# Hybrid layer: differential attention beside a two-directional state-space scan

A Trainium2 kernel in Tile, and a series of changes to it. Each change is traced through the code, then its result is given.

The first part normalises 128-token chunks, projects them on TensorE with operands split into a high and a low part, and parks the results in DRAM tiles such as `xbc_d`, `z_d` and `kH_d`. `unit` issues one unit's matmuls, the first step of a queued fill, the stores that the previous unit deferred, the previous unit's evacuation `hold["ev"]`, and the rest of the fill. The state-space scan runs as such fills beside the projections. The attention part is a pipeline over `frame(i)`, which makes the scores of unit i while older units are combined, transposed and multiplied with V. Tagged pools hand out a fixed number of slots in first-write order, and generated waits order the engines over those slots and over the DRAM tiles.

## The inputs

The reference program's inputs, by name, type and shape:

~~~text
x_prompt: float32 [1, 128, 1024]
x_sample: float32 [1, 2048, 1024]
cache_k: float32 [1, 1, 256, 8, 128]
cache_v: float32 [1, 1, 256, 8, 128]
state_ssd: float32 [1, 1, 2, 16, 64, 64]
c: float32 [1, 1024]
c_ctx: float32 [1024]
w_mod: float32 [1, 1024, 3072]
b_mod: float32 [1, 3072]
norm_g: float32 [1, 1024]
w_in: float32 [1, 1024, 6688]
lambda_q1: float32 [1, 64]
lambda_k1: float32 [1, 64]
lambda_q2: float32 [1, 64]
lambda_k2: float32 [1, 64]
subln_g: float32 [1, 128]
conv_w: float32 [1, 3, 1536]
conv_b: float32 [1, 1536]
dt_bias: float32 [1, 2, 16]
A_log: float32 [1, 2, 16]
D_skip: float32 [1, 16]
ssd_norm_g: float32 [1, 1024]
w_out: float32 [1, 2048, 1024]
final_g: float32 [1024]
~~~

## The kernel

This version passes the check below. Parts that the changes do not touch are left out, as marked.

~~~python
import math
from collections import deque
from contextlib import ExitStack
import concourse.bass as bass
import concourse.tile as tile
from concourse import mybir
F32 = mybir.dt.float32
F32R = mybir.dt.float32r
BF16 = mybir.dt.bfloat16
AF = mybir.ActivationFunctionType
ALU = mybir.AluOpType
AX = mybir.AxisListType
PSUM = bass.MemoryType.PSUM
DRAM = bass.MemoryType.DRAM
P = 128
D = 1024
KT = D // P
SEQ = 128
LAT = 2048
T = SEQ + LAT
NCH = T // P
PAST = 256
NKEY = LAT + PAST
NH = 8
HS = 16
EPS = 1e-6
LAM_INIT = 0.8 - 0.6 * math.exp(0.0)
QK_SCALE = 0.125
C_Q, C_K, C_V, C_G, C_Z, C_X, C_DT = 0, 1024, 2048, 3072, 4096, 5120, 6656
HALVES = (
# ... lines 31 to 33 left out
R_C, R_CTX, R_NG, R_BM, R_SG, R_CW, R_CB, R_SUB, R_END = 0, 8, 16, 24, 48, 56, 92, 104, 105
SHUF = list(range(16, 32)) + list(range(16))
def body(tc, I, O):
# ... lines 37 to 40 left out
    dp = es.enter_context(tc.tile_pool(name="dram", bufs=1, space=DRAM))
    qH_d = dp.tile([NH, P, T], F32, name="qH_d")
    qL_d = dp.tile([NH, P, T], F32, name="qL_d")
    kH_d = dp.tile([NH, P, T + PAST], F32, name="kH_d")
    kL_d = dp.tile([NH, P, T + PAST], F32, name="kL_d")
    vH_d = dp.tile([T + PAST, D], F32, name="vH_d")
    vL_d = dp.tile([T + PAST, D], F32, name="vL_d")
    g_d = dp.tile([NH, P, T], F32, name="g_d")
    z_d = dp.tile([KT, P, T], F32, name="z_d")
    xbc_d = dp.tile([12, P, T], F32, name="xbc_d")
    xt_d = dp.tile([NCH, P, D], F32, name="xt_d")
    row_d = dp.tile([NCH, 32, P], F32, name="row_d")
    hf_d = dp.tile([NCH, 64, D], F32, name="hf_d")
    sb_d = dp.tile([NCH, 64, D], F32, name="sb_d")
    yH_d = dp.tile([KT, P, T], F32, name="yH_d")
    yL_d = dp.tile([KT, P, T], F32, name="yL_d")
    woH_d = dp.tile([16, P, D], F32, name="woH_d")
    woL_d = dp.tile([16, P, D], F32, name="woL_d")
    gate_d = dp.tile([2, D], F32, name="gate_d")
    att_d = dp.tile([NH, P, T], F32, name="att_d")
    rs_d = dp.tile([NCH, NH, P], F32, name="rs_d")
    cp = es.enter_context(tc.tile_pool(name="const", bufs=1))
    cst = cp.tile([P, 4 * P], F32, name="cst")
    load(out=cst, in_=I["cst"])
    ident, triu, tril, ones = (cst[:, i * P:(i + 1) * P] for i in range(4))
    eps_t = cp.tile([P, 1], F32, name="eps_t")
    nc.vector.memset(eps_t, EPS)
    prm = cp.tile([P, R_END], F32, name="prm")
    cond = cp.tile([P, 16], F32, name="cond")
    sc1 = cp.tile([P, KT, 2], F32, name="sc1")
    sh1 = cp.tile([P, KT, 2], F32, name="sh1")
    wsc = cp.tile([P, 16], F32, name="wsc")
    nlam = cp.tile([P, 1], F32, name="nlam")
    l1c = cp.tile([P, NCH, NH], F32, name="l1c")
    ssq = cp.tile([P, NCH, NH], F32, name="ssq")
    def x_of(c):
        return I["x_prompt"][0] if c == 0 else I["x_sample"][0, (c - 1) * P:c * P, :]
# ... lines 78 to 80 left out
    later = []
    hold = {"ev": None}
    def unit(pe, nfill=1):
        nonlocal later
        ev = pe()
        old, later = later, []
        its = [fills.popleft()() for _ in range(min(nfill, len(fills)))]
        its = [it for it in its if it is not None]
        for it in its:
            next(it, None)
        for f in old:
            f()
        if hold["ev"]:
            hold["ev"]()
        for it in its:
            for _ in it:
                pass
        hold["ev"] = ev
    def drain():
        nonlocal later
        if hold["ev"]:
            hold["ev"]()
            hold["ev"] = None
        old, later = later, []
        for f in old:
            f()
    def store(**kw):
        later.append(lambda: load(**kw))
    p1 = ExitStack()
    psA = p1.enter_context(tc.tile_pool(name="psA", bufs=3, space=PSUM))
    psB = p1.enter_context(tc.tile_pool(name="psB", bufs=1, space=PSUM))
    hp = p1.enter_context(tc.tile_pool(name="hp", bufs=3))
    xp = p1.enter_context(tc.tile_pool(name="xp", bufs=3))
    wp = p1.enter_context(tc.tile_pool(name="wp", bufs=2))
    dtp = p1.enter_context(tc.tile_pool(name="dtp", bufs=1))
    dt_all = dtp.tile([P, NCH, 32], F32, name="dt_all")
    a_all = dtp.tile([P, NCH, 32], F32, name="a_all")
    w_all = dtp.tile([P, NCH, 32], F32, name="w_all")
    dec_all = dtp.tile([P, NCH, 32], F32, name="dec_all")
    na_b = dtp.tile([P, NCH, 16], F32, name="na_b")
    dtb = dtp.tile([P, 32], F32, name="dtb")
    Ab = dtp.tile([P, 32], F32, name="Ab")
    dsk = dtp.tile([P, KT], F32, name="dsk")
    def bank(tag):
        return psB.tile([P, 512], F32, tag=tag, name=f"ps_{tag}", bufs=(1 if tag == "cb" else 2))
    hcur = {}
    xs_of = {}
    def prep_x(half, b):
        t0, n = HALVES[half][b]
        r = []
        for i in range(n // P):
            xt = xp.tile([P, D], F32, tag="x", name="xt")
            load(out=xt, in_=x_of(t0 // P + i))
            r.append(xt)
        xs_of[half, b] = r
    def scale_x(half, b):
        for xt in xs_of[half, b]:
            junk = xp.tile([P, D], BF16, tag="htmp", name="junk", bufs=2)
            st = xp.tile([P, 2], F32, tag="st", name="st", bufs=4)
            nc.scalar.activation(out=junk, in_=xt, func=AF.Square, accum_out=st[:, 0:1])
            nc.scalar.activation(out=st[:, 1:2], in_=st[:, 0:1], func=AF.Sqrt, scale=1.0 / D, bias=eps_t)
            nc.vector.reciprocal(out=st[:, 0:1], in_=st[:, 1:2])
            nc.gpsimd.tensor_scalar(out=xt, in0=xt, scalar1=st[:, 0:1], scalar2=1.0, op0=ALU.mult, op1=ALU.mult)
    def build_block(half, b):
        t0, n = HALVES[half][b]
        xts = xs_of.pop((half, b))
        hH = hp.tile([P, KT, 384], F32R, tag="hH", name=f"hH{half}{b}")
        hL = hp.tile([P, KT, 384], F32R, tag="hL", name=f"hL{half}{b}")
        segs = ((0, P, 1), (P, n, 0)) if t0 == 0 else ((0, n, 0),)
        for kt in range(KT):
# ... lines 151 to 153 left out
            tmp = xp.tile([P, 512], F32, tag="htmp", name="htmp", bufs=2)
            for s, e, j in segs:
                sc, sh = sc1[:, kt, j:j + 1], sh1[:, kt, j:j + 1]
                nc.scalar.activation(out=hH[:, kt, s:e], in_=ps[:, s:e], func=AF.Identity, scale=sc, bias=sh)
                nc.vector.tensor_scalar(out=tmp[:, s:e], in0=ps[:, s:e], scalar1=sc, scalar2=sh,
                                        op0=ALU.mult, op1=ALU.add)
            (nc.gpsimd if kt % 2 else nc.vector).tensor_tensor(
                out=hL[:, kt, :n], in0=tmp[:, :n], in1=hH[:, kt, :n].bitcast(F32), op=ALU.subtract)
        hcur[half, b] = (hH, hL)
    def qkgz_cols():
        r = [("z", i, C_Z + i * P) for i in range(8)]
        for h in range(8):
            r += [("k", h, C_K + h * P), ("q", h, C_Q + h * P)]
        return r + [("g", i, C_G + i * P) for i in range(8)]
# ... lines 168 to 170 left out
    def dma_w(i):
        if i < len(wseq) and i not in raws:
            raw = wp.tile([P, KT, P], F32, tag="wr", name="wr")
            load(out=raw, in_=w_in[:, :, wseq[i][2]:wseq[i][2] + P])
            raws[i] = raw
    def split_w(i):
        if i < len(wseq) and i not in wtiles:
            wH = wp.tile([P, KT, P], F32R, tag="wH", name="wH")
            wL = wp.tile([P, KT, P], F32R, tag="wL", name="wL")
            nc.scalar.copy(out=wH, in_=raws[i])
            nc.gpsimd.tensor_tensor(out=wL, in0=raws[i], in1=wH.bitcast(F32), op=ALU.subtract)
            wtiles[i] = (wH, wL)
    def proj(i, half, b):
# ... lines 184 to 186 left out
        ps = psA.tile([P, 512], F32, tag="acc", name="ps_p")
# ... lines 188 to 192 left out
    def advance(i, b):
        if b == 0:
            dma_w(i + 2)
        elif b == 1:
            split_w(i + 1)
    with tc.tile_pool(name="mod", bufs=1) as mp:
        rows = mp.tile([P, P], F32, name="rows")
        nc.gpsimd.memset(rows, 0.0)
        r1 = lambda ap: ap.rearrange("(r p) -> r p", p=P)
        load(out=rows[R_C:R_C + 8], in_=r1(I["c"][0]))
        load(out=rows[R_CTX:R_CTX + 8], in_=r1(I["c_ctx"]))
# ... lines 204 to 210 left out
        for g in range(4):
            wm = mp.tile([P, KT, 512], F32, tag="wm", name=f"wm{g}", bufs=4)
# ... lines 213 to 224 left out
        lv = mp.tile([P, 4, 64], F32, name="lv")
        for i, n in enumerate(("lambda_q1", "lambda_k1", "lambda_q2", "lambda_k2")):
            nc.scalar.dma_start(out=lv[:, i, :], in_=I[n].to_broadcast([P, 64]))
        lpr = mp.tile([P, 2, 64], F32, name="lpr")
        nc.vector.tensor_tensor(out=lpr, in0=lv[:, 0:4:2, :], in1=lv[:, 1:4:2, :], op=ALU.mult)
        lsm = mp.tile([P, 2], F32, name="lsm")
# ... lines 231 to 255 left out
    vp_cm = tc.tile_pool(name="vp", bufs=1)
    vp = vp_cm.__enter__()
    halo = vp.tile([P, 12, 2], F32, name="halo")
    vw = {}
    def v_load(half, g):
        n = 288 if g == 3 else 256
        raw = vp.tile([P, KT, 288], F32, tag="vr", name="vr", bufs=1)
        load(out=raw[:, :, :256], in_=w_in[:, :, C_V + g * 256:C_V + (g + 1) * 256])
        if g == 3:
            load(out=raw[:, :, 256:288], in_=w_in[:, :, C_DT:C_DT + 32])
        vw[half, g] = (raw, n)
    def v_split(half, g):
        raw, n = vw[half, g]
        wH = vp.tile([P, KT, 288], F32R, tag="vwH", name="vwH", bufs=2)
        wL = vp.tile([P, KT, 288], F32R, tag="vwL", name="vwL", bufs=2)
        nc.scalar.copy(out=wH[:, :, :n], in_=raw[:, :, :n])
        nc.vector.tensor_tensor(out=wL[:, :, :n], in0=raw[:, :, :n], in1=wH[:, :, :n].bitcast(F32),
                                op=ALU.subtract)
        vw[half, g] = (wH, wL, n)
    def v_unit(half, g, b, i, c):
# ... lines 276 to 278 left out
        ps = psA.tile([P, 512], F32, tag="acc", name="ps_v")
# ... lines 280 to 283 left out
        def ev():
            cs = slice(g * 256, (g + 1) * 256)
            vH = vp.tile([P, 256], F32R, tag="vH", name="vH", bufs=2)
            vL = vp.tile([P, 256], F32, tag="vL", name="vL", bufs=3)
# ... lines 288 to 291 left out
            if c == 0:
                vf = vp.tile([P, 256], F32, tag="vL", name="vf", bufs=3)
# ... lines 294 to 299 left out
    def x_unit(i, half, b):
        ct = wseq[i][1]
        t0, n = HALVES[half][b]
        if b == 0:
            craws[half] = vp.tile([P, 1156], F32, tag="craw", name="craw", bufs=2)
# ... lines 305 to 307 left out
        def ev():
# ... lines 309 to 327 left out
            acc = vp.tile([P, 1152], F32, tag="cacc", name="cacc", bufs=2)
# ... lines 329 to 335 left out
            if half == 0:
                store(out=xbc_d[ct, :, 0:P], in_=acc[:, 0:P])
                store(out=xbc_d[ct, :, P:1151], in_=acc[:, 129:1152])
            else:
                store(out=xbc_d[ct, :, 1151:T], in_=acc[:, 0:1025])
        return ev
    def wo_split(kt, q):
        cs = slice(q * 256, (q + 1) * 256)
        raw = vp.tile([P, 256], F32, tag="wo", name="wo", bufs=2)
# ... lines 345 to 348 left out
        oH = vp.tile([P, 256], F32R, tag="woH", name="woH", bufs=1)
        nc.scalar.copy(out=oH, in_=raw)
        nc.vector.tensor_tensor(out=raw, in0=raw, in1=oH.bitcast(F32), op=ALU.subtract)
        store(out=woH_d[kt, :, cs], in_=oH.bitcast(F32))
        store(out=woL_d[kt, :, cs], in_=raw)
    gacc = {}
    def gate_part(hf, kt):
        cs = slice(2 * D + hf * 512, 2 * D + hf * 512 + 512)
        wg = vp.tile([P, 512], F32, tag="wg", name="wg", bufs=2)
        load(out=wg, in_=w_mod[:, kt, cs])
        yield
        for j in range(2):
            if kt == 0:
                gacc[j] = vp.tile([P, 512], F32, tag=f"ga{j}", name="gacc", bufs=1)
                nc.vector.tensor_scalar(out=gacc[j], in0=wg, scalar1=cond[:, j * 8:j * 8 + 1], scalar2=None,
                                        op0=ALU.mult)
            else:
                nc.vector.scalar_tensor_tensor(out=gacc[j], in0=wg, scalar=cond[:, j * 8 + kt:j * 8 + kt + 1],
                                               in1=gacc[j], op0=ALU.mult, op1=ALU.add)
    def gate_sum(hf):
        yield
        for j in range(2):
            ps = bank("y")
            mm(ps, lhsT=ones, rhs=gacc[j], start=True, stop=True)
            gr = vp.tile([1, 512], F32, tag="gr", name="gr", bufs=1)
            load(out=gr, in_=I["b_mod"][:, 2 * D + hf * 512:2 * D + hf * 512 + 512])
            nc.vector.tensor_tensor(out=gr, in0=gr, in1=ps[0:1, :], op=ALU.add)
            load(out=gate_d[j:j + 1, hf * 512:(hf + 1) * 512], in_=gr)
    p1a = tc.manual_schedule()
    p1a.__enter__()
    gates = [g for hf in range(2) for g in [lambda hf=hf, kt=kt: gate_part(hf, kt) for kt in range(8)]
             + [lambda hf=hf: gate_sum(hf)]]
    fills.extend(gates)
    fills.extend([lambda kt=kt, q=q: wo_split(kt, q) for kt in range(16) for q in range(4)])
# ... lines 383 to 390 left out
    for half in range(2):
        chunks = [(b, i, (t0 // P) + i) for b, (t0, n) in enumerate(HALVES[half]) for i in range(n // P)]
        for g in range(4):
            for k, (b, i, c) in enumerate(chunks):
                if g == 0 and half == 0 and k in (1, 4):
                    bb = 1 if k == 1 else 2
                    build_block(0, bb)
                    if bb == 1:
                        prep_x(0, 2)
                        scale_x(0, 2)
                if g == 0 and half == 1 and k == 3:
                    build_block(1, 2)
                unit(lambda: v_unit(half, g, b, i, c), 0 if g == 0 and half == 0 else 1)
                if k == 1 and g < 3:
                    v_load(half, g + 1)
                if k == 5 and g < 3:
                    v_split(half, g + 1)
            if g == 3:
                split_w(wi)
        for ct in range(12):
            for b in range(3):
                unit(lambda: x_unit(wi, half, b), 1)
                if ct == 10 and half == 0 and b == 0:
                    prep_x(1, 0)
                if ct == 10 and half == 0 and b == 1:
                    scale_x(1, 0)
                if ct == 11 and half == 0 and b == 1:
                    build_block(1, 0)
                    prep_x(1, 1)
                    scale_x(1, 1)
                    v_load(1, 0)
                if ct == 11 and half == 0 and b == 2:
                    v_split(1, 0)
                    build_block(1, 1)
# ... lines 425 to 434 left out
    pb_cm = tc.tile_pool(name="pb", bufs=2, reuse_waits="tile")
    pb = pb_cm.__enter__()
    vc_cm = tc.tile_pool(name="vc", bufs=1, side="right", reuse_waits="tile")
    vc = vc_cm.__enter__()
    def cached_v(t):
        rt = slice(t * P, (t + 1) * P)
        cv = vc.tile([P, D], F32, tag="cv", name="cv", bufs=2)
        load(out=cv, in_=I["cache_v"][0, 0, rt].rearrange("t h d -> t (h d)"))
        yield
        cvH = vc.tile([P, D], F32R, tag="cvH", name="cvH", bufs=2)
# ... lines 445 to 448 left out
    def cached_k(t):
        rt = slice(t * P, (t + 1) * P)
        ck = vc.tile([P, D], F32, tag="cv", name="ck", bufs=2)
        load(out=ck, in_=I["cache_k"][0, 0, rt].rearrange("t h d -> t (h d)"))
        yield
        ckH = vc.tile([P, D], F32R, tag="cvH", name="ckH", bufs=2)
        ckL = vc.tile([P, D], F32, tag="cvL", name="ckL", bufs=1)
# ... lines 456 to 466 left out
    def dt_chain():
        t_a, t_b, t_c = (vc.tile([P, NCH, 32], F32, name=n, tag=n) for n in ("t_a", "t_b", "t_c"))
# ... lines 469 to 501 left out
    def dt_rows(c0):
# ... lines 503 to 507 left out
        rw = vc.tile([32, 512], F32, tag="rw", name="rw", bufs=2)
# ... lines 509 to 512 left out
    def ssd_states(sp):
        xbs, xks, bds, xws, hns = {}, {}, {}, {}, {}
        st = {}
        def init_state():
            s0 = sp.tile([P, KT, 2, 64], F32, tag="xb", name="s0", bufs=2)
# ... lines 518 to 520 left out
            hT = sp.tile([P, D], F32, tag="h", name="h_f", bufs=2)
# ... lines 522 to 529 left out
        def a0(c):
            xb = sp.tile([P, 10, P], F32, tag="xb", name="xb", bufs=2)
            load(out=xb, in_=xbc_d[0:10, :, c * P:(c + 1) * P].rearrange("f p t -> p f t"))
            xbs[c] = xb
        def a1(c):
            xb = xbs.pop(c)
            xk = sp.tile([P, D], F32, tag="xk", name="xk", bufs=2)
            bd = sp.tile([P, 4, 2, 64], F32, tag="bd", name="bd", bufs=2)
# ... lines 538 to 550 left out
        def a2(c):
            xk = xks.pop(c)
            r = []
            for g in range(4):
                xw = sp.tile([P, 2, 256], F32, tag="xw", name="xw", bufs=5)
# ... lines 556 to 562 left out
        def a3(c):
            bd, xw = bds.pop(c), xws.pop(c)
            h = st.get("h")
            hn = sp.tile([P, D], F32, tag="h", name="h_f", bufs=2) if c else None
            sb = sp.tile([P, D], F32, tag="sb", name="s_b", bufs=2)
# ... lines 568 to 587 left out
        def final0():
            yield
            sb = st["s0"]
            so = sp.tile([P, KT, P], F32, tag="xb", name="so", bufs=2)
# ... lines 592 to 597 left out
            for d in range(2):
                store(out=O["new_state"][0, 0, d].rearrange("(t e) p n -> (e p) t n", e=2),
                      in_=so[:, :, d * 64:(d + 1) * 64])
        def pipe(k):
            if 0 <= k - 3 < NCH:
                a3(k - 3)
            if 0 <= k - 1 < NCH:
                a1(k - 1)
            yield
            if 0 <= k - 2 < NCH:
                a2(k - 2)
            if 0 <= k < NCH:
                a0(k)
# ... lines 611 to 613 left out
    def ssd_outputs(sp):
        order = list(range(NCH - 1, -1, -1))
        G = [(c, g) for c in order for g in range(4)]
        W, CK = {}, {}
        hprev = {}
        fin = {}
        def loads(j):
# ... lines 621 to 623 left out
            if g == 0:
                k = CK[c] = {}
                k["bt"] = sp.tile([P, 2, P], F32, tag="bt", name="bt", bufs=2)
                load(out=k["bt"], in_=xbc_d[8:10, :, ts].rearrange("f p t -> p f t"))
                k["cd"] = sp.tile([P, 4, P], F32, tag="cd", name="cd", bufs=2)
# ... lines 629 to 632 left out
            for d in range(2):
                w[d] = sp.tile([P, 4, P], F32, tag=f"ar{d}", name=f"ar{d}", bufs=3 - d)
# ... lines 635 to 638 left out
            w["xk"] = sp.tile([P, 256], F32, tag="xk", name="xk2", bufs=3)
            load(out=w["xk"], in_=xt_d[c, :, gs])
            if c:
                w["hc"] = sp.tile([P, 256], F32, tag=f"hc{g}", name="hc", bufs=2)
# ... lines 643 to 645 left out
                else:
                    w["sv"] = sp.tile([P, 256], F32, tag="sv", name="sv", bufs=2)
                    load(out=w["sv"][64:128], in_=sb_d[c + 1, :, gs])
            w["xT"] = sp.tile([P, 2, P], F32, tag="xT", name="xT", bufs=4)
            load(out=w["xT"], in_=xbc_d[2 * g:2 * g + 2, :, ts].rearrange("f p t -> p f t"))
            w["zs"] = sp.tile([P, 2, P], F32, tag="zs", name="zs", bufs=4)
            load(out=w["zs"], in_=z_d[2 * g:2 * g + 2, :, ts].rearrange("f p t -> p f t"))
        def stage_a1(j):
            c, g = G[j]
            w, k = W[j], CK[c]
            hs = slice(g * 4, g * 4 + 4)
            hb = slice(16 + g * 4, 20 + g * 4)
            bc4 = lambda ap: ap.unsqueeze(2).to_broadcast([P, 4, P])
            w["df"] = sp.tile([P, 4, P], F32, tag="df", name="df", bufs=1)
            db = sp.tile([P, 4, P], F32, tag="db", name="db", bufs=1)
            nc.gpsimd.affine_select(out=w["df"], in_=bc4(dt_all[:, c, hs]), compare_op=ALU.is_ge, fill=0.0, base=0,
                                    pattern=[[0, 4], [1, P]], channel_multiplier=-1)
            nc.gpsimd.affine_select(out=db, in_=bc4(dt_all[:, c, hb]), compare_op=ALU.is_ge, fill=0.0, base=0,
                                    pattern=[[0, 4], [-1, P]], channel_multiplier=1)
            w["db"] = db
            if c:
                ea = w["ea"] = sp.tile([P, 4, P], F32, tag="ea", name="ea", bufs=2)
                nc.scalar.activation(out=ea[0:64], in_=w[0][0:64], func=AF.Exp)
                nc.scalar.activation(out=ea[64:128], in_=w[1][64:128], func=AF.Exp)
                nc.gpsimd.tensor_tensor(out=ea, in0=ea, in1=k["cd"][:, g].unsqueeze(1).to_broadcast([P, 4, P]),
                                        op=ALU.mult)
            nc.vector.tensor_tensor(out=w[0], in0=w[0], in1=bc4(a_all[:, c, hs]), op=ALU.subtract)
            for i in range(4):
                nc.scalar.activation(out=w[1][:, i], in_=w[1][:, i], func=AF.Identity,
                                     bias=na_b[:, c, g * 4 + i:g * 4 + i + 1])
            if c:
                if c < NCH - 1:
                    nc.gpsimd.tensor_tensor(
                        out=h64(w["hc"][64:128]), in0=h64(hprev[g][64:128]),
                        in1=dec_all[64:128, c + 1, hb].unsqueeze(2).to_broadcast([64, 4, 64]), op=ALU.mult)
                    nc.gpsimd.tensor_tensor(out=w["hc"][64:128], in0=w["hc"][64:128], in1=w["sv"][64:128], op=ALU.add)
                hprev[g] = w["hc"]
            nc.gpsimd.tensor_tensor(out=w["xT"], in0=w["xT"],
                                    in1=dsk[:, 2 * g:2 * g + 2].unsqueeze(2).to_broadcast([P, 2, P]), op=ALU.mult)
            o = (g % 2) * 64
            w["cb"] = bank("cb")
            mm(w["cb"][:, :P], lhsT=k["bt"][o:o + 64, g // 2, :], rhs=k["cd"][o:o + 64, g, :], start=True, stop=True)
        def stage_a2(j):
            w = W[j]
# ... lines 690 to 707 left out
        def stage_e(j):
            c, g = G[j]
            w = W.pop(j)
            y = sp.tile([P, 2, P], F32, tag="y", name="y", bufs=8)
# ... lines 712 to 717 left out
        def fin1(c):
            k = CK[c]
            k["yH"] = sp.tile([P, KT, P], F32R, tag="yH", name="yH", bufs=1)
            for g in range(4):
                nc.scalar.activation(out=k["yH"][:, 2 * g:2 * g + 2].bitcast(F32), in_=k["y"][g], func=AF.Square)
            k["sq"] = sp.tile([P, P], F32, tag="sq", name="sq", bufs=2)
            nc.vector.tensor_reduce(out=k["sq"], in_=k["yH"].bitcast(F32).rearrange("p f t -> p t f"), axis=AX.X,
                                    op=ALU.add)
        def fin2(c):
            k = CK[c]
            pn = bank("cb")
            mm(pn[:, :P], lhsT=ones, rhs=k["sq"], start=True, stop=True)
            nc.scalar.activation(out=k["sq"], in_=pn[:, :P], func=AF.Sqrt, scale=1.0 / D, bias=eps_t)
            nc.vector.reciprocal(out=k["sq"], in_=k["sq"])
# ... lines 732 to 766 left out
    def rope_load(half):
        t0 = HALVES[half][0][0]
        lo = max(t0 - SEQ, 0)
        rp = pb.tile([P, 2, 1024], F32, tag="rope", name="rope", bufs=1)
        for i, n in enumerate(("cos", "sin")):
            load(out=rp[:, i, :], in_=I[n][:, lo:lo + 1024])
        ropes[half] = (rp, lo)
    def out_split(dH, dL, h, t, n, src, sL, scale):
        sH = pb.tile([P, 384], F32R, tag="sH", name="sH", bufs=3)
        nc.scalar.activation(out=sH[:, :n], in_=src, func=AF.Copy, scale=scale)
        nc.vector.scalar_tensor_tensor(out=sL, in0=src, scalar=scale, in1=sH[:, :n].bitcast(F32),
                                       op0=ALU.mult, op1=ALU.subtract)
        store(out=dH[h, :, t:t + n], in_=sH[:, :n].bitcast(F32))
        store(out=dL[h, :, t:t + n], in_=sL)
    def b_unit(i, half, b):
# ... lines 782 to 785 left out
        if kind in "gz":
            def ev():
                so = pb.tile([P, 384], F32, tag="cc", name="so", bufs=4)
                nc.scalar.activation(out=so[:, :n], in_=ps[:, :n], func=AF.Silu)
                store(out=(g_d if kind == "g" else z_d)[h, :, t0:t0 + n], in_=so[:, :n])
# ... lines 791 to 793 left out
        def ev():
            rp, lo = ropes[half]
            s = 0
            if t0 == 0:
                s = P
                kl = pb.tile([P, 384], F32, tag="cc", name="kl", bufs=4)
# ... lines 800 to 808 left out
            shf = pb.tile([P, 384], F32, tag="shf", name="shf")
            nc.vector.stream_shuffle(out=shf[:, :m], in_=ps[:, s:n], mask=SHUF)
            cc = pb.tile([P, 384], F32, tag="cc", name="cc", bufs=4)
# ... lines 812 to 816 left out
    def run_fill(f):
        it = f()
        if it is not None:
            for _ in it:
                pass
    rope_load(1)
    pre = [lambda: dt_chain(), lambda: dt_sums()] + [lambda c0=c0: dt_rows(c0) for c0 in range(0, NCH, 4)]
    pre += [lambda t=t: cached_v(t) for t in range(2)] + [lambda t=t: cached_k(t) for t in range(2)]
    seqs = {1: [], 0: []}
    for half, base in ((1, 24), (0, 56)):
        for i in range(base, base + 32):
            for b in range(3):
                seqs[half].append((i, half, b))
    def run_units(us, fl, hooks=None):
        done = 0
        for k, u in enumerate(us):
# ... lines 833 to 838 left out
            unit(lambda: b_unit(*u), n)
            if hooks and k in hooks:
                hooks[k]()
    split_w(24)
    sB = seqs[1]
    run_units(sB[:11], pre)
    drain()
    vc_cm.__exit__(None, None, None)
    spA_cm = tc.tile_pool(name="spA", bufs=1, side="right", reuse_waits="tile")
    spA = spA_cm.__enter__()
# ... lines 849 to 851 left out
    drain()
    spA_cm.__exit__(None, None, None)
    spC_cm = tc.tile_pool(name="spC", bufs=1, side="right", reuse_waits="tile")
    spC = spC_cm.__enter__()
    sC = ssd_outputs(spC)
    nB = 32
    last = len(sB) - 41
    def h_pre():
        prep_x(0, 0)
    def h_scale():
        scale_x(0, 0)
    def h_b0():
        build_block(0, 0)
        prep_x(0, 1)
        scale_x(0, 1)
        rope_load(0)
    def h_b1():
        build_block(0, 1)
        prep_x(0, 2)
        scale_x(0, 2)
    run_units(sB[41:], sC[:nB], {last - 6: h_pre, last - 5: h_scale, last - 2: h_b0, last - 1: h_b1})
    sAh = seqs[0]
    hooks = {1: lambda: build_block(0, 2)}
    run_units(sAh[:24], [], hooks)
    n2 = 24 + 2 * (len(sC) - nB) if 24 + 2 * (len(sC) - nB) < 90 else 84
    run_units(sAh[24:n2], sC[nB:])
    drain()
    drain()
    spC_cm.__exit__(None, None, None)
    kvp_cm = tc.tile_pool(name="kvp", bufs=1, side="right", reuse_waits="tile")
    kvp = kvp_cm.__enter__()
    NG = NKEY // 768
    Kt, Vt = {}, {}
    def load_k(h, m, j):
        t = kvp.tile([P, 768], F32R, tag="K", name="K", bufs=9)
        for r, src in enumerate((kH_d, kL_d)):
            load(out=t[r * 64:r * 64 + 64].bitcast(F32),
                 in_=src[h, m * 64:m * 64 + 64, SEQ + j * 768:SEQ + (j + 1) * 768])
        Kt[h, m, j] = t
    def load_v(h, l, g):
        t = kvp.tile([P, 6, P], F32R, tag="V", name="V", bufs=8)
        src = (vH_d, vL_d)[l]
        load(out=t.bitcast(F32),
             in_=src[SEQ + g * 768:SEQ + (g + 1) * 768, h * P:(h + 1) * P].rearrange("(k p) d -> p k d", p=P))
        Vt[h, l, g] = t
    for m in range(2):
        for j in range(NG):
            load_k(0, m, j)
    for g in range(NG):
        for l in range(2):
            load_v(0, l, g)
    run_units(sAh[n2:], [])
    drain()
    drain()
    pb_cm.__exit__(None, None, None)
    p1.close()
    p2 = ExitStack()
    psS = p2.enter_context(tc.tile_pool(name="psS", bufs=2, space=PSUM, reuse_waits="tile"))
    psT = p2.enter_context(tc.tile_pool(name="psT", bufs=2, space=PSUM, reuse_waits="tile"))
    psO = p2.enter_context(tc.tile_pool(name="psO", bufs=1, space=PSUM, reuse_waits="tile"))
    sp2 = p2.enter_context(tc.tile_pool(name="sp2", bufs=2, reuse_waits="tile"))
    pq_t = psO.tile([P, 512], F32, tag="ssq", name="pq")
    class Obj:
        pass
    def load_q(h, t):
        qt = sp2.tile([P, 2, 2, 256], F32R, tag="q", name="q", bufs=2)
        for l, src in enumerate((qH_d, qL_d)):
            for r in range(2):
                load(out=qt[r * 64:r * 64 + 64, l].bitcast(F32),
                     in_=src[h, :, t:t + 256].rearrange("(m p) t -> p m t", p=64))
        return qt
    NU = NH * 16
    U, PR = {}, {}
    def get_pair(p):
        if p not in PR:
            pr = PR[p] = Obj()
            pr.h, pr.t = p // 8, SEQ + (p % 8) * 256
            pr.q = load_q(pr.h, pr.t)
        return PR[p]
    def get_unit(i):
        if i not in U:
            u = U[i] = Obj()
            u.pr = get_pair(i // 2)
            u.h, u.c, u.qo = i // 16, 1 + i % 16, (i % 2) * P
            u.S, u.mx = {}, sp2.tile([P, 2, 4], F32, tag="mx", name="mx", bufs=4)
            u.sm = sp2.tile([P, 4], F32, tag="sm", name="sm", bufs=4)
        return U[i]
    def s_chunk(i, k):
        u = get_unit(i)
        m, j = k // NG, k % NG
        if j == 0:
            u.S[m] = sp2.tile([P, NKEY], F32, tag=f"S{m}", name=f"S{m}", bufs=3)
        ps = psS.tile([P, 2, 512], F32, tag="S", name="ps_s")
        kt = Kt[u.h, m, j]
        for l in range(2):
            for a in range(2):
                mm(ps[:, a, :384], lhsT=u.pr.q[:, l, m, u.qo:u.qo + P], rhs=kt[:, a * 384:(a + 1) * 384],
                   start=l == 0, stop=l == 1)
        nc.vector.tensor_scalar(
            out=u.S[m][:, j * 768:(j + 1) * 768].rearrange("p (a b) -> p a b", a=2), in0=ps[:, :, :384],
            scalar1=1.0, scalar2=None, op0=ALU.mult, op1=ALU.max, accum_out=u.mx[:, m, j:j + 1])
    def s_exp(i, m):
        u = U[i]
        nc.vector.tensor_reduce(out=u.mx[:, m, 3:4], in_=u.mx[:, m, 0:NG], axis=AX.X, op=ALU.max, negate=True)
        l = l1c[:, u.c, u.h:u.h + 1] if m == 0 else u.sm[:, 0:1]
        nc.scalar.activation(out=u.S[m], in_=u.S[m], func=AF.Exp, bias=u.mx[:, m, 3:4], accum_out=l)
    def combine(i):
        u = U[i]
        nc.vector.reciprocal(out=u.sm[:, 1:2], in_=u.sm[:, 0:1])
        nc.vector.scalar_tensor_tensor(out=u.sm[:, 2:3], in0=l1c[:, u.c, u.h:u.h + 1], scalar=nlam,
                                       in1=u.sm[:, 1:2], op0=ALU.mult, op1=ALU.mult)
        for j in range(NG):
            sl = slice(j * 768, (j + 1) * 768)
            nc.gpsimd.tensor_scalar(out=u.S[1][:, sl], in0=u.S[1][:, sl], scalar1=u.sm[:, 2:3], scalar2=1.0,
                                    op0=ALU.mult, op1=ALU.mult)
            nc.gpsimd.tensor_tensor(out=u.S[0][:, sl], in0=u.S[0][:, sl], in1=u.S[1][:, sl], op=ALU.add)
    def t_high(i, t):
        u = U[i]
        if i % 2 == 0:
            if t == 0:
                u.pr.a = []
            u.pr.a.append((sp2.tile([P, 3, 256], F32R, tag="aH", name="aH", bufs=10),
                           sp2.tile([P, 3, 256], F32R, tag="aL", name="aL", bufs=10)))
        ps = psT.tile([P, 512], F32, tag="T", name="ps_t")
        for k in range(3):
            kt = t * 3 + k
            nc.tensor.transpose(ps[:, k * P:(k + 1) * P], u.S[0][:, kt * P:(kt + 1) * P], ident)
        src = ps[:, :384].rearrange("p (k q) -> p k q", q=P)
        u.pt = getattr(u, "pt", {})
        u.pt[t] = src
        nc.scalar.copy(out=u.pr.a[t][0][:, :, u.qo:u.qo + P], in_=src)
    def t_low(i, t):
        u = U[i]
        aH, aL = u.pr.a[t]
        sl = slice(u.qo, u.qo + P)
        nc.vector.tensor_tensor(out=aL[:, :, sl], in0=u.pt[t], in1=aH[:, :, sl].bitcast(F32), op=ALU.subtract)
    def av_kt(p, kt):
        pr = PR[p]
        if kt == 0:
            pr.o = psO.tile([P, 512], F32, tag="o", name="ps_o")
        aH, aL = pr.a[kt // 3]
        vH, vL = Vt[pr.h, 0, kt // 6], Vt[pr.h, 1, kt // 6]
        for n, (v, a) in enumerate(((vH, aH), (vH, aL), (vL, aH))):
            mm(pr.o[:, :256], lhsT=v[:, kt % 6, :], rhs=a[:, kt % 3, :], start=kt == 0 and n == 0,
               stop=kt == 17 and n == 2)
    def av_out(p):
        pr = PR[p]
        rw = sp2.tile([P, 256], F32, tag="rw", name="rw", bufs=2)
        nc.scalar.copy(out=rw, in_=pr.o[:, :256])
        pr.sq = sp2.tile([P, 256], F32, tag="sq", name="sq2", bufs=2)
        nc.scalar.activation(out=pr.sq, in_=pr.o[:, :256], func=AF.Square)
        store(out=att_d[pr.h, :, pr.t:pr.t + 256], in_=rw)
    def ssq_mm(h, c, sq):
        o = (h * NCH + c) * 2
        mm(pq_t[:, o:o + 2], lhsT=sq, rhs=ones[:, 0:2], start=True, stop=True)
    def av_ssq(p):
        pr = PR.pop(p)
        for i in range(2):
            ssq_mm(pr.h, pr.t // P + i, pr.sq[:, i * P:(i + 1) * P])
    pstate = {}
    def pr_load(r):
        st = pstate[r] = Obj()
        hs = slice(r * 4, r * 4 + 4)
        st.q = sp2.tile([P, 2, 2, 4, P], F32R, tag="qp", name="qp", bufs=1)
# ... lines 1016 to 1020 left out
        st.k = sp2.tile([P, 2, 4, P], F32R, tag="kp", name="kp", bufs=1)
# ... lines 1022 to 1025 left out
        st.v = sp2.tile([P, 2, 512], F32R, tag="vp", name="vp", bufs=1)
        for l, src in enumerate((vH_d, vL_d)):
            load(out=st.v[:, l].bitcast(F32), in_=src[0:P, r * 512:(r + 1) * 512])
    def pr_s(r):
        st = pstate[r]
        ps = psS.tile([P, 2, 512], F32, tag="S", name="ps_sp")
# ... lines 1032 to 1036 left out
        st.sm = sp2.tile([P, 4, 8], F32, tag="smp", name="smp", bufs=2)
        st.S = sp2.tile([P, 8, P], F32, tag="Sp", name="Sp", bufs=1)
# ... lines 1039 to 1054 left out
    def pr_t(r):
        st = pstate[r]
        ps = psT.tile([P, 512], F32, tag="T", name="ps_tp")
        for h in range(4):
            nc.tensor.transpose(ps[:, h * P:(h + 1) * P], st.S[:, h], ident)
        st.a = sp2.tile([P, 2, 512], F32R, tag="ap", name="ap", bufs=1)
        nc.scalar.copy(out=st.a[:, 0], in_=ps)
        nc.vector.tensor_tensor(out=st.a[:, 1], in0=ps, in1=st.a[:, 0].bitcast(F32), op=ALU.subtract)
    def pr_av(r):
        st = pstate[r]
        ps = psO.tile([P, 512], F32, tag="o", name="ps_op")
# ... lines 1066 to 1069 left out
        rw = sp2.tile([P, 512], F32, tag="Sp", name="rwp", bufs=1)
        nc.scalar.copy(out=rw, in_=ps)
        st.sq = sp2.tile([P, 512], F32, tag="kp", name="sqp", bufs=1)
        nc.scalar.activation(out=st.sq, in_=ps, func=AF.Square)
        store(out=att_d[r * 4:r * 4 + 4, :, 0:P].rearrange("h p t -> p h t"),
              in_=rw.rearrange("p (h t) -> p h t", t=P))
    def pr_ssq(r):
        st = pstate.pop(r)
        for h in range(4):
            ssq_mm(r * 4 + h, 0, st.sq[:, h * P:(h + 1) * P])
    extra = {}
    for r in range(2):
        o = r * 2
        extra.setdefault((o, 0), []).append(lambda r=r: pr_load(r))
        extra.setdefault((o, 3), []).append(lambda r=r: pr_s(r))
        extra.setdefault((o + 1, 0), []).append(lambda r=r: pr_c(r))
        extra.setdefault((o + 1, 3), []).append(lambda r=r: pr_t(r))
        extra.setdefault((o + 1, 4), []).append(lambda r=r: pr_av(r))
        extra.setdefault((o + 1, 5), []).append(lambda r=r: pr_ssq(r))
    def frame(i):
        nonlocal later
        live = i < NU
        if live:
            get_unit(i)
            if i % 2 == 1 and i + 1 < NU:
                get_pair((i + 1) // 2)
        ti = i - 2
        tl = 0 <= ti < NU
        ap = (i - 4) // 2 if i >= 4 else -1
        al = 0 <= ap < NU // 2
        ak = (i % 2) * 9
        for k in range(6):
            old, later = later, []
            if live:
                s_chunk(i, k)
            for f in extra.get((i, k), []):
                f()
            if al:
                for kt in range(ak + (k * 9) // 6, ak + ((k + 1) * 9) // 6):
                    av_kt(ap, kt)
            if k == 1 and i % 2 == 0 and 0 <= ap - 1 < NU // 2:
                av_ssq(ap - 1)
            if tl and k == 1:
                t_high(ti, 0)
                t_high(ti, 1)
            if k == 2:
                if live:
                    pass
                if tl:
                    t_low(ti, 0)
                    t_low(ti, 1)
                if live:
                    s_exp(i, 0)
                if 0 <= i - 1 < NU:
                    combine(i - 1)
            if tl and k == 3:
                t_high(ti, 2)
                t_high(ti, 3)
            if tl and k == 4:
                t_low(ti, 2)
                t_low(ti, 3)
                t_high(ti, 4)
                t_high(ti, 5)
            if k == 5:
                if tl:
                    t_low(ti, 4)
                    t_low(ti, 5)
                if live:
                    s_exp(i, 1)
                if al and i % 2 == 1:
                    av_out(ap)
            for f in old:
                f()
            if live:
                h, r = i // 16, i % 16
                if r == 15 and h + 1 < NH and k >= 1 and k <= 3:
                    load_k(h + 1, 1, k - 1)
                if r == 5 and h + 1 < NH and k < 3:
                    load_k(h + 1, 0, k)
                if r == 6 and h + 1 < NH and k < 2:
                    load_v(h + 1, k, 0)
            j = i - 16
            if j >= 0 and j % 16 == 2 and j // 16 + 1 < NH and k == 4:
                load_v(j // 16 + 1, 0, 1)
                load_v(j // 16 + 1, 1, 1)
            if j >= 0 and j % 16 == 3 and j // 16 + 1 < NH and k == 2:
                load_v(j // 16 + 1, 0, 2)
                load_v(j // 16 + 1, 1, 2)
        if i - 3 in U:
            U.pop(i - 3)
    for i in range(NU + 6):
        frame(i)
    if (NU // 2 - 1) in PR:
        av_ssq(NU // 2 - 1)
    drain()
    drain()
    nc.vector.tensor_copy(out=ssq.rearrange("p c h -> p h c"),
                          in_=pq_t[:, :NH * NCH * 2].rearrange("p (h c two) -> p h c two", h=NH, two=2)[:, :, :, 0])
    nc.vector.tensor_tensor(out=l1c, in0=l1c, in1=l1c, op=ALU.mult)
    nc.vector.tensor_scalar(out=l1c, in0=l1c, scalar1=EPS, scalar2=None, op0=ALU.mult)
    nc.vector.scalar_tensor_tensor(out=ssq, in0=ssq, scalar=1.0 / P, in1=l1c, op0=ALU.mult, op1=ALU.add)
    nc.scalar.activation(out=ssq, in_=ssq, func=AF.Sqrt)
    nc.vector.reciprocal(out=ssq, in_=ssq)
    sv = ssq.rearrange("p c h -> p (c h)")
    pr_ = psS.tile([P, 2, 512], F32, tag="S", name="ps_r")
    nc.tensor.transpose(pr_[:, 0, :P], sv[:, 0:P], ident)
    nc.tensor.transpose(pr_[:8, 1, :P], sv[:, P:P + 8], ident)
    rr = sp2.tile([P, 2, P], F32, tag="rw", name="rr", bufs=2)
# ... lines 1178 to 1182 left out
    p2.close()
    kvp_cm.__exit__(None, None, None)
    psF = es.enter_context(tc.tile_pool(name="psF", bufs=8, space=PSUM, reuse_waits="tile"))
    p3 = es.enter_context(tc.tile_pool(name="p3", bufs=1, reuse_waits="tile"))
    wos = {}
    KORD = list(range(8, 16)) + list(range(8))
    cats, prep, gts = {}, {}, {}
    def load_wo(kt):
        ws = []
        for l, src in enumerate((woH_d, woL_d)):
            wt = p3.tile([P, D], F32R, name=f"wo{l}_{kt}")
            load(out=wt.bitcast(F32), in_=src[kt])
            ws.append(wt)
        wos[kt] = ws
    def load_y(c):
        ts = slice(c * P, (c + 1) * P)
        for l, src in enumerate((yH_d, yL_d)):
            ct = p3.tile([P, KT, P], F32R, tag=f"c{l}", name=f"c{l}", bufs=3)
            load(out=ct.bitcast(F32), in_=src[:, :, ts].rearrange("f p t -> p f t"))
            cats[c, 1, l] = ct
    def load_a(c):
        ts = slice(c * P, (c + 1) * P)
        raw = p3.tile([P, KT, P], F32, tag="raw", name="raw", bufs=1)
        load(out=raw, in_=att_d[:, :, ts].rearrange("f p t -> p f t"))
        rb = p3.tile([P, KT, P], F32, tag="rb", name="rb", bufs=1)
        load(out=rb, in_=rs_d[c].unsqueeze(0).to_broadcast([P, KT, P]))
        ga = p3.tile([P, KT, P], F32, tag="ga", name="ga", bufs=1)
        load(out=ga, in_=g_d[:, :, ts].rearrange("f p t -> p f t"))
        prep[c] = (raw, rb, ga)
    def make_a(c):
        raw, rb, ga = prep.pop(c)
        nc.gpsimd.tensor_tensor(out=rb, in0=rb, in1=ga, op=ALU.mult)
        nc.vector.tensor_tensor(out=raw, in0=raw, in1=rb, op=ALU.mult)
        aH = p3.tile([P, KT, P], F32R, tag="a0", name="a0", bufs=1)
        aL = p3.tile([P, KT, P], F32R, tag="a1", name="a1", bufs=1)
        nc.scalar.copy(out=aH, in_=raw)
        nc.vector.tensor_tensor(out=aL, in0=raw, in1=aH.bitcast(F32), op=ALU.subtract)
        cats[c, 0, 0], cats[c, 0, 1] = aH, aL
    psf = {}
    def mms(c, kt):
        if c not in psf:
            psf[c] = [psF.tile([P, 512], F32, tag="F", name="ps_f") for _ in range(2)]
# ... lines 1225 to 1230 left out
    def load_x3(c):
        xr = p3.tile([P, D], F32, tag="xr", name="xr", bufs=1)
        load(out=xr, in_=x_of(c))
        if c < 2:
            gt = p3.tile([P, D], F32, tag="gt", name="gt", bufs=1)
            load(out=gt, in_=gate_d[1 - c:2 - c, :].to_broadcast([P, D]))
            gts["t"] = gt
        gts[c] = (xr, gts["t"])
    def finish_out(c):
        xr, gt = gts.pop(c)
        ps = psf.pop(c)
        o = p3.tile([P, D], F32, tag="o", name="o", bufs=2)
# ... lines 1243 to 1246 left out
        st = p3.tile([P, 2], F32, tag="st", name="st3", bufs=2)
# ... lines 1248 to 1258 left out
    fg = p3.tile([P, D], F32, name="fg")
# ... lines 1260 to 1286 left out
_INS = ["x_prompt", "x_sample", "cache_k", "cache_v", "state_ssd", "c", "c_ctx", "w_mod", "b_mod", "norm_g",
        "w_in", "lambda_q1", "lambda_k1", "lambda_q2", "lambda_k2", "subln_g", "conv_w", "conv_b", "dt_bias",
        "A_log", "D_skip", "ssd_norm_g", "w_out", "final_g"]
_OUTS = [("y_prompt", (1, SEQ, D)), ("y_sample", (1, LAT, D)), ("new_k", (1, 1, SEQ, NH, P)),
# ... lines 1291 to 1304 left out
def kernel(**inputs):
# ... lines 1306 to 1312 left out
    for n, a in given.items():
        a = np.ascontiguousarray(a)
        arrays[f"in_{n}"] = a
        I[n] = nc.dram_tensor(f"in_{n}", a.shape, mybir.dt.from_np(a.dtype), kind="ExternalInput").ap()
    for n, s in _OUTS:
        O[n] = nc.dram_tensor(f"out_{n}", s, F32, kind="ExternalOutput").ap()
# ... lines 1319 to 1323 left out
~~~

## The check

Each version is built for the chip and then run in the instruction-level simulator with its race detector on. The run must end, and the outputs must be finite and agree with the reference within bounds. A version can fail by a data race (a PSUM bank conflict among them), a semaphore race, a deadlock, NaN or inf, wrong values, a read of memory that it has not written, or a refusal by the build. The simulator fills memory that was never written with NaN and refuses most reads of bytes that still belong to an earlier tile. Tile gives a tile its slot at its first write; tiles of one tag take their slots in the order in which the code first writes them, while other ready work may be reordered; a deadlock over slots is found when the kernel is built.

## Change 1, to the kernel above

~~~diff
--- before.py
+++ after.py
@@ -921,6 +921,7 @@
                      in_=src[h, :, t:t + 256].rearrange("(m p) t -> p m t", p=64))
         return qt
     NU = NH * 16
+    AVN = (1, 1, 1, 1, 0, 1, 2)
     U, PR = {}, {}
     def get_pair(p):
         if p not in PR:
@@ -950,9 +951,12 @@
         nc.vector.tensor_scalar(
             out=u.S[m][:, j * 768:(j + 1) * 768].rearrange("p (a b) -> p a b", a=2), in0=ps[:, :, :384],
             scalar1=1.0, scalar2=None, op0=ALU.mult, op1=ALU.max, accum_out=u.mx[:, m, j:j + 1])
+    def s_max(i):
+        u = U[i]
+        for m in range(2):
+            nc.vector.tensor_reduce(out=u.mx[:, m, 3:4], in_=u.mx[:, m, 0:NG], axis=AX.X, op=ALU.max, negate=True)
     def s_exp(i, m):
         u = U[i]
-        nc.vector.tensor_reduce(out=u.mx[:, m, 3:4], in_=u.mx[:, m, 0:NG], axis=AX.X, op=ALU.max, negate=True)
         l = l1c[:, u.c, u.h:u.h + 1] if m == 0 else u.sm[:, 0:1]
         nc.scalar.activation(out=u.S[m], in_=u.S[m], func=AF.Exp, bias=u.mx[:, m, 3:4], accum_out=l)
     def combine(i):
@@ -1095,49 +1099,28 @@
                 get_pair((i + 1) // 2)
         ti = i - 2
         tl = 0 <= ti < NU
+        xl = 0 <= i - 1 < NU
         ap = (i - 4) // 2 if i >= 4 else -1
         al = 0 <= ap < NU // 2
-        ak = (i % 2) * 9
-        for k in range(6):
+        ak = iter(range((i % 2) * 9, (i % 2) * 9 + 9))
+        def av(n):
+            if al:
+                for _ in range(n):
+                    kt = next(ak, None)
+                    if kt is not None:
+                        av_kt(ap, kt)
+        for k in range(5):
             old, later = later, []
             if live:
                 s_chunk(i, k)
             for f in extra.get((i, k), []):
                 f()
-            if al:
-                for kt in range(ak + (k * 9) // 6, ak + ((k + 1) * 9) // 6):
-                    av_kt(ap, kt)
+            if xl and k == 0:
+                s_exp(i - 1, 0)
+                s_exp(i - 1, 1)
+            av(AVN[k])
             if k == 1 and i % 2 == 0 and 0 <= ap - 1 < NU // 2:
                 av_ssq(ap - 1)
-            if tl and k == 1:
-                t_high(ti, 0)
-                t_high(ti, 1)
-            if k == 2:
-                if live:
-                    pass
-                if tl:
-                    t_low(ti, 0)
-                    t_low(ti, 1)
-                if live:
-                    s_exp(i, 0)
-                if 0 <= i - 1 < NU:
-                    combine(i - 1)
-            if tl and k == 3:
-                t_high(ti, 2)
-                t_high(ti, 3)
-            if tl and k == 4:
-                t_low(ti, 2)
-                t_low(ti, 3)
-                t_high(ti, 4)
-                t_high(ti, 5)
-            if k == 5:
-                if tl:
-                    t_low(ti, 4)
-                    t_low(ti, 5)
-                if live:
-                    s_exp(i, 1)
-                if al and i % 2 == 1:
-                    av_out(ap)
             for f in old:
                 f()
             if live:
@@ -1149,12 +1132,43 @@
                 if r == 6 and h + 1 < NH and k < 2:
                     load_v(h + 1, k, 0)
             j = i - 16
-            if j >= 0 and j % 16 == 2 and j // 16 + 1 < NH and k == 4:
+            if j >= 0 and j % 16 == 3 and j // 16 + 1 < NH and k == 2:
                 load_v(j // 16 + 1, 0, 1)
                 load_v(j // 16 + 1, 1, 1)
-            if j >= 0 and j % 16 == 3 and j // 16 + 1 < NH and k == 2:
-                load_v(j // 16 + 1, 0, 2)
-                load_v(j // 16 + 1, 1, 2)
+        if tl:
+            t_high(ti, 0)
+            t_high(ti, 1)
+        if live:
+            s_chunk(i, 5)
+        for f in extra.get((i, 5), []):
+            f()
+        av(AVN[5])
+        if tl:
+            t_low(ti, 0)
+            t_low(ti, 1)
+            t_high(ti, 2)
+            t_high(ti, 3)
+        if xl:
+            combine(i - 1)
+        av(AVN[6])
+        if tl:
+            t_low(ti, 2)
+            t_low(ti, 3)
+        av(9)
+        if tl:
+            t_high(ti, 4)
+            t_high(ti, 5)
+        if al and i % 2 == 1:
+            av_out(ap)
+        if tl:
+            t_low(ti, 4)
+            t_low(ti, 5)
+        if live:
+            s_max(i)
+        j = i - 16
+        if j >= 0 and j % 16 == 3 and j // 16 + 1 < NH:
+            load_v(j // 16 + 1, 0, 2)
+            load_v(j // 16 + 1, 1, 2)
         if i - 3 in U:
             U.pop(i - 3)
     for i in range(NU + 6):
~~~

The change reorders the attention frame: s_max comes late in its unit's frame, s_exp runs one frame later, and the av_kt, t_high, t_low and load_v calls move. Two things are to be checked: whether each S0 tile has passed s_exp and combine before t_high reads it, and whether each load_v follows the last av_kt on the V slot it reuses and precedes the first av_kt needing its data.

Frame u runs `s_chunk(u, 0)` to `s_chunk(u, 5)` and calls `s_max(u)` after them, when all six partial maxima are written. Frame u+1 calls `s_exp(u, 0)` and `s_exp(u, 1)` at k = 0 and `combine(u)` after the loop. `t_high(u, 0)` to `t_high(u, 5)` come in frame u+2, since `ti = i - 2`. The three S0 slots suffice: unit u+3 first writes in frame u+3. The transposes read finished tiles.

`av` issues 1+1+1+1+0+1+2 = 7 steps and `av(9)` the last two, nine per frame. Head h's last pair runs kt 0 to 8 in frame 16h+18 and kt 9 to 17 in frame 16h+19. With eight V slots, group 1 of head h+1 takes the slots of head h's group 0, read last at kt 5 of frame 16h+18; its load is in frame 16h+19 at `k == 2`.

Group 2 takes group 1's slots after `av(9)` of frame 16h+19, behind kt 11. Head h+1 first needs them at kt 6 of frame 16h+20 and kt 12 of frame 16h+21, so both loads sit between. The ten `aH` and ten `aL` slots suffice too: in an even frame tiles 4 and 5 of the new pair take the slots of tiles 0 and 1 of the pair before, and `t_high(ti, 4)` stands after `av(9)`, behind kt 0 to 8.

Verdict: it passes the check.

Result: the version passed the check.

## Change 2, to the kernel above

This one passes the check and is taken as given; a later change starts from it.

~~~diff
--- before.py
+++ after.py
@@ -636,7 +636,7 @@
                      in_=row_d[c, d * 16 + g * 4:d * 16 + g * 4 + 4, :].rearrange(
                          "h t -> (h t)").unsqueeze(0).to_broadcast([P, 512]))
             gs = slice(g * 256, (g + 1) * 256)
-            w["xk"] = sp.tile([P, 256], F32, tag="xk", name="xk2", bufs=3)
+            w["xk"] = sp.tile([P, 256], F32, tag="xk", name="xk2", bufs=4)
             load(out=w["xk"], in_=xt_d[c, :, gs])
             if c:
                 w["hc"] = sp.tile([P, 256], F32, tag=f"hc{g}", name="hc", bufs=2)
~~~

## Change 3, to the kernel above

~~~diff
--- before.py
+++ after.py
@@ -151,7 +151,7 @@
             ps = bank("tr")
             for i in range(n // P):
                 nc.tensor.transpose(ps[:, i * P:(i + 1) * P], xts[i][:, kt * P:(kt + 1) * P], ident)
-            tmp = xp.tile([P, 512], F32, tag="htmp", name="htmp", bufs=2)
+            tmp = xp.tile([P, 384], F32, tag="htmp", name="htmp", bufs=2)
             for s, e, j in segs:
                 sc, sh = sc1[:, kt, j:j + 1], sh1[:, kt, j:j + 1]
                 nc.scalar.activation(out=hH[:, kt, s:e], in_=ps[:, s:e], func=AF.Identity, scale=sc, bias=sh)
~~~

The change narrows the tile tmp in build_block, under the tag htmp, from 512 to 384 F32 columns. Two things are to be checked: whether every slice tmp[:, s:e] and tmp[:, :n] stays within 384 columns for all blocks in HALVES, and whether the htmp slots remain large enough for junk, the D-column BF16 tile that scale_x allocates under the same tag.

`build_block` uses `tmp` in two places: `out=tmp[:, s:e]` inside the loop over `segs`, and `in0=tmp[:, :n]` in the subtraction. The segments are `((0, P, 1), (P, n, 0))` or `((0, n, 0),)`, so e never exceeds n, and together they write columns 0 to n - 1 without a gap. The statements beside them write `hH[:, kt, s:e]` and `hL[:, kt, :n]`, and both of those tiles are `[P, KT, 384]`. So n is bounded by 384 for every block, and the narrower `tmp` holds every slice; nothing beyond column n - 1 is read.

`junk` has D = 1024 columns of BF16, 1024 × 2 = 2048 bytes per partition. `tmp` had 512 × 4 = 2048 bytes and now has 384 × 4 = 1536. Slots of one tag take the size of the tag's largest tile, which stays 2048 bytes because of `junk`. The two `htmp` slots keep their size, `junk` fits exactly, and the order in which `junk` and `tmp` are first written is untouched.

Verdict: it passes the check.

Result: the version passed the check.

## Change 4, on top of change 2

~~~diff
--- before.py
+++ after.py
@@ -370,10 +370,10 @@
         for j in range(2):
             ps = bank("y")
             mm(ps, lhsT=ones, rhs=gacc[j], start=True, stop=True)
-            gr = vp.tile([1, 512], F32, tag="gr", name="gr", bufs=1)
+            gr = vp.tile([1, 512], F32, tag="wg", name="gr", bufs=2)
             load(out=gr, in_=I["b_mod"][:, 2 * D + hf * 512:2 * D + hf * 512 + 512])
             nc.vector.tensor_tensor(out=gr, in0=gr, in1=ps[0:1, :], op=ALU.add)
-            load(out=gate_d[j:j + 1, hf * 512:(hf + 1) * 512], in_=gr)
+            store(out=gate_d[j:j + 1, hf * 512:(hf + 1) * 512], in_=gr)
     p1a = tc.manual_schedule()
     p1a.__enter__()
     gates = [g for hf in range(2) for g in [lambda hf=hf, kt=kt: gate_part(hf, kt) for kt in range(8)]
~~~

The change moves gr in gate_sum to the tag wg with two slots and writes gate_d through store instead of an immediate load. Two things are to be checked: whether both rows of gate_d are written before load_x3 reads them, and whether the deferred stores of gr are issued before the next gate_part first writes a wg tile into a slot gr holds.

`gate_sum(hf)` makes one store per j, so two calls make four, covering both rows and both halves of `gate_d`. `load_x3` reads `gate_d[1 - c:2 - c, :]` into pool `p3`, opened after the whole attention part and several `drain()` calls. The rows precede their readers in the code.

Tag `wg` has two slots. In the unit that takes `gate_sum(0)`, the closing `for _ in it:` writes two `gr` tiles, filling both, and puts their two stores into `later`. The next unit takes `gate_part` for hf = 1, kt = 0. Its `next(it, None)` runs `load(out=wg, in_=w_mod[:, kt, cs])` before `for f in old:` issues the `gr` stores.

This stretch keeps its written order under `tc.manual_schedule()`, and `store` issues through the same `load`. The Trainium skill, page "DMA: Bandwidth & Descriptors", says a DMA's semaphore wait happens on the issuing sequencer before dispatch. The `wg` load, third tile for two slots, waits for a `gr` slot; that slot waits for its store; the store stands behind the load.

Verdict: it deadlocks.

Result: the version deadlocked.

~~~text
DeadlockException: Deadlock detected!
Tile wg_1234 (needed by I-1235, InstDMACopy from kernel.py::358) is waiting for a slot of tag 'wg' (without tag= or offset=, a tile's tag is its name) of pool 'vp' (bufs=2); all of that tag's slots are held by gr_1201, gr_1206.
Tile vH_1277 (needed by I-1279, InstTensorCopy from kernel.py::288) is waiting for a slot of tag 'vH' (without tag= or offset=, a tile's tag is its name) of pool 'vp' (bufs=2); all of that tag's slots are held by vH_1195, vH_1240.
Tile ps_v_1324 (needed by I-1325, InstMatmult from kernel.py::281) is waiting for a slot of tag 'acc' of pool 'psA' (bufs=3); all of that tag's slots are held by ps_v_1209, ps_v_1248, ps_v_1288.
If the tiles on a line above must be live at the same time, raise bufs= for their tag or give some of them another tag.
[cut]
~~~
